# A change to a kernel

A Trainium2 kernel in raw Bass. Each change is traced through the code before it is run; then its result is given, and at the end why.

## The inputs

From the reference program:

~~~python
D_MODEL = 1024
BATCH = 1
SEQ = 512
DEPTH = 2
LRU_WIDTH = D_MODEL
LRU_BLOCKS = 8
LRU_BLOCK_W = LRU_WIDTH // LRU_BLOCKS
CONV_W = 4
LRU_C = 8.0
MLA_HEADS = 8
QK_NOPE = 128
QK_ROPE = 64
QK_HEAD = QK_NOPE + QK_ROPE
V_HEAD = D_MODEL // MLA_HEADS
Q_RANK = 256
KV_RANK = 128
ROPE_THETA = 10000.0
Q_BLOCK = 128
D_FF = -(-8 * D_MODEL // (3 * 256)) * 256
EPS = 1e-6
D_IN = LRU_WIDTH + Q_RANK + KV_RANK + QK_ROPE + 2 * D_MODEL
IN_SPLIT_POINTS = (LRU_WIDTH,
                   LRU_WIDTH + Q_RANK,
                   LRU_WIDTH + Q_RANK + KV_RANK,
                   LRU_WIDTH + Q_RANK + KV_RANK + QK_ROPE,
                   LRU_WIDTH + Q_RANK + KV_RANK + QK_ROPE + D_MODEL)
DEPTH_2 = 1
D_MIX = D_MODEL
MLSTM_WIDTH = D_MIX // 2
MLSTM_HEADS = 4
MLSTM_HEAD_DIM = MLSTM_WIDTH // MLSTM_HEADS
MLSTM_CHUNK = 64
CONV_WIDTH = 4
POOL_WIDTH = D_MIX - MLSTM_WIDTH
POOL_WINDOWS = (2, 4, 8, 16)
POOL_GROUPS = len(POOL_WINDOWS)
N_EXPERTS = 32
TOP_K = 4
def setup_inputs(seed=0):
    out = dict(first_inputs(seed))
    for name, value in second_inputs(seed + 1).items():
        if name != "x":
            out[name + "_2"] = value
    return out
def setup_inputs(seed=0):
    import zlib
    import numpy as np
    out = dict(_drawn_inputs(seed))
    spreads = {}
    factors = {'lru_ba': 8.0,
     'lru_bx': 4.388,
     'q_norm_g': 8.0,
     'kv_norm_g': 5.631,
     'ig_b_2': 64.0,
     'b_gate_2': 8.0,
     'b_up_2': 24.771,
     'b_down_2': 8.0,
     'head_norm_g_2': 2.855}
    for name, (base, spread) in spreads.items():
        noise = np.random.default_rng([zlib.crc32(name.encode()), seed]).standard_normal(out[name].shape)
        drawn = base * np.exp(spread * noise) if base else spread * noise
        out[name] = __import__('jax').numpy.asarray(drawn.astype(out[name].dtype))
    for name, factor in factors.items():
        out[name] = (out[name] * factor).astype(out[name].dtype)
    return out
~~~

## The kernel

This version passes the check below. Parts that the changes do not touch are left out, as marked.

~~~python
from contextlib import ExitStack
import numpy as np
import concourse.bass as bass
from concourse import mybir
F32 = mybir.dt.float32
F32R = mybir.dt.float32r
BF16 = mybir.dt.bfloat16
I32 = mybir.dt.int32
U32 = mybir.dt.uint32
ACT = mybir.ActivationFunctionType
ALU = mybir.AluOpType
AX = mybir.AxisListType
P = 128
D = 1024
S = 512
KD = D // P
NT = S // P
DEPTH = 2
HEADS = 8
NOPE, ROPE = 128, 64
QR, KVR = 256, 128
DFF = 2816
NF = DFF // P // 2
# ... lines 24 to 27 left out
C_GB = C_GA + D
# ... lines 29 to 32 left out
K_ID, K_J2, K_ONE = 0, 128, 256
K_INVF, K_SG, K_PH, K_E6, K_E5, K_MOD = 384, 385, 386, 387, 388, 389
# ... lines 35 to 42 stand in the diff
SLOT = 2048
class Signals:
    def __init__(self, nc, ctx, names, at):
        self.sem = {n: ctx.enter_context(nc.semaphore(n)) for n in names.split()}
        self.count = {n: 0 for n in self.sem}
        self.at, self.known = at, dict(at)
    def inc(self, name, number=None, also=(), n=1):
        self.count[name] += n
        for key in [(name, number), *also]:
            self.at[key] = (name, self.count[name])
        return self.sem[name], n
    def event(self, name, number=None):
        sem, value = self.known[name, number] if self.known else (next(iter(self.sem)), 1)
        return self.sem[sem], value
    def last(self, name):
        return self.sem[name], self.count[name]
# ... lines 59 to 65 left out
    for half in range(2):
# ... lines 67 to 78 left out
def first_groups():
    first, g = {}, 0
    for kind, i, _ in W_CHUNKS:
        first[kind, i] = g
# ... lines 83 to 87 left out
def split3(pe, out, lhi, llo, rhi, rlo, start, stop):
    pe.matmul(out, lhi, rhi, start=start, stop=False)
    pe.matmul(out, lhi, rlo, start=False, stop=False)
    return pe.matmul(out, llo, rhi, start=False, stop=stop)
# ... lines 92 to 112 left out
def layer_loads(sp, l, sg, m, W):
# ... lines 114 to 120 left out
    for n, (kind, i, _) in enumerate(CHUNKS):
# ... lines 122 to 128 left out
        raw = m["RAW"][:, slot, :]
# ... lines 130 to 135 left out
                sp.wait_ge(*sg.event("raw_used", n - RAW_SLOTS)).then_inc(sg.sem[f"raw_in{slot}"], 16)
            continue
        if kind in ("lru", "q", "ga", "gb"):
# ... lines 139 to 144 left out
        elif kind == "uq":
            parts = []
            for k in range(2):
                dst = raw[:, k * 1024:(k + 1) * 1024].rearrange("p (h n) -> p h n", h=4)
                src = w_uq[:, k, 4 * i:4 * i + 4, :]
# ... lines 150 to 159 left out
        else:
            half, j = divmod(i, KD)
            parts = [(raw[:, 0:NF * P].rearrange("p (k n) -> p k n", k=NF),
                      w_fo[:, half * NF:(half + 1) * NF, j * P:(j + 1) * P])]
        for dst, src in parts:
# ... lines 165 to 170 left out
SCALE = (NOPE + ROPE) ** -0.5
def layer_act(act, sg, m, b):
    K, X, HH = m["K"], m["X"], m["HH"]
# ... lines 174 to 188 left out
    def norm(t, eps):
        act.wait_ge(*sg.event("stat", t))
        act.activation(m["rstd"][:], b[4][:], ACT.Sqrt, bias=K[:, eps:eps + 1], scale=1.0 / D).then_inc(*sg.inc("act_root", t))
        scale, shift = (8, 0) if t == 0 else (32, 24)
# ... lines 193 to 232 left out
    for n, (kind, i, _) in enumerate(W_CHUNKS):
# ... lines 234 to 284 left out
    for h in range(-2, HEADS):
        if 0 <= h + 1 < HEADS:
            for q in Q_ORDER:
# ... lines 288 to 291 left out
                act.activation(m["P2"][:, (h + 1) % 2, P_AT[q]:P_AT[q] + w], score_bank(b, q), ACT.Exp,
                                       bias=m["nm"][:, n % 8:n % 8 + 1], scale=SCALE,
# ... lines 294 to 320 left out
    for q in range(2 * NF):
        half, j = divmod(q, NF)
# ... lines 323 to 333 left out
def layer_dve(v, sg, m, b):
    f = lambda t: t.bitcast(F32)
    K, X, HH, HL, vec, mod = m["K"], m["X"], m["HH"], m["HL"], m["vec"], m["mod"]
    fed, nw = [0], [0]
    def ada():
# ... lines 339 to 342 left out
        acc, raw = m["acc"][:, i % 2, :], m["RAW"][:, c % RAW_SLOTS, :]
# ... lines 344 to 437 left out
    for n, (kind, i, _) in enumerate(W_CHUNKS):
# ... lines 439 to 516 left out
            v.scalar_tensor_tensor(m["to"][:], m["tgb"][:, h, :], 1.0, b[7][:], ALU.add, ALU.mult).then_inc(*sg.inc("step_dve"))
# ... lines 518 to 520 left out
    def residual(kind, i, count, gain, also=()):
# ... lines 522 to 532 left out
        half, j = divmod(q, NF)
# ... lines 534 to 555 left out
def layer_pe(pe, sg, m, b):
    K, HH, HL = m["K"], m["HH"], m["HL"]
    one = K[:, K_ONE:K_ONE + P]
# ... lines 559 to 576 left out
    def dense(kind, i, xh=HH, xl=HL, norm=None):
# ... lines 578 to 613 left out
    for kind, i in (("ga", 2), ("ga", 3), ("gb", 0), ("gb", 1), ("gb", 2), ("gb", 3)):
# ... lines 615 to 621 left out
        ins = split3(pe, out[:], m["ckvh"][:, tok], m["ckvl"][:, tok], ukv_hi[:, c:c + 512], ukv_lo[:, c:c + 512], True, True)
# ... lines 623 to 685 left out
    for half in range(2):
# ... lines 687 to 704 left out
def start_program(engine, who, sg, m, b, W):
    K = m["K"]
# ... lines 707 to 718 left out
    if who == "dve":
# ... lines 720 to 750 left out
        for n, i in enumerate(ADA_DVE):
            acc, raw = m["acc"][:, n % 2, :], m["ada0"][:, i % ADA_SLOTS, :]
# ... lines 753 to 795 left out
def tensors(nc, ctx):
    m = {}
    def at(name, kib, shape, dtype=F32):
        m[name] = nc.alloc_sbuf_tensor_at(name, [shape[0], *shape[1:]], dtype, offset=BASE + int(kib * KB))
# ... lines 800 to 851 left out
    up = lambda size: (size + 31) // 32 * 32
# ... lines 853 to 864 left out
def program(nc, W, at):
    with ExitStack() as ctx:
# ... lines 867 to 870 left out
        mix = Signals(nc, ctx, MIX_SIGNALS, at.setdefault("mix", {}))
        route = Signals(nc, ctx, ROUTE_SIGNALS, at.setdefault("route", {}))
# ... lines 873 to 879 stand in the diff
        block = ctx.enter_context(nc.Block())
        def phase_end(eng, n):
            eng.drain().then_inc(arrived, 1)
            eng.wait_ge(go, n)
        def gather(sp):
            sp.wait_ge(arrived, 4)
            sp.sem_clear(arrived)
            sp.nop().then_inc(go, 1)
        def blocks(eng, who):
            eng.wait_ge(*route.event("bei"))
# ... lines 890 to 897 stand in the diff
                start_program(eng, who, start, m, b, W)
            else:
                eng.memset(m["zero"][:], 0.0)
            phase_end(eng, 1)
            with eng.Fori(0, DEPTH) as l:
# ... lines 903 to 944 left out
def constants():
    K = np.zeros((P, NK), np.float32)
# ... lines 947 to 950 left out
    K[:, K_MASK:K_MASK + P] = np.where(i[None, :] > i[:, None], -1e30, 0.0)
    half = ROPE // 2
    K[:, K_INVF] = (np.float64(10000.0) ** (-(np.arange(half) * 2) / ROPE)).astype(np.float32)[i % half]
    K[:, K_SG] = np.where((i >= 64) & (i < 96), -1.0, 1.0)
    K[:, K_PH] = np.where(i < 64, np.pi / 2, 0.0)
    K[:, K_TRI:K_TRI + P] = i[None, :] >= i[:, None]
# ... lines 957 to 964 stand in the diff
    return np.ascontiguousarray(np.asarray(v).reshape(-1, P).T)
def layer_vectors(i, l):
    parts = [i["b_ada"][l], i["conv_w"][l], i["conv_b"][l], i["lru_ba"][l], i["lru_bx"][l], i["lru_a_param"][l],
             i["q_norm_g"][l], i["kv_norm_g"][l]]
    return np.concatenate([columns(p) for p in parts], axis=1)
def block_vectors(i):
    v = np.zeros((P, NV2), np.float32)
    for at, name in ((V2_FIN, "final_norm_g"), (V2_N1, "norm1_g_2"), (V2_CW, "conv_w_2"), (V2_HN, "head_norm_g_2"),
                     (V2_PS, "pool_scale_2"), (V2_N2, "norm2_g_2")):
        c = columns(i[name])
        v[:, at:at + c.shape[1]] = c
# ... lines 976 to 992 stand in the diff
MIX_COLUMN = {"gate": 2048, "qk": 0, "v": 1024, "o": 1536, "u": 2056}
MIX_AT = {c: n for n, c in enumerate(MIX_CHUNKS)}
def mix_groups():
    first, g = {}, 0
    for c in MIX_CHUNKS:
        first[c] = g
# ... lines 999 to 1003 left out
def mix_program(engine, who, sg, m, b, W):
    f = lambda t: t.bitcast(F32)
    K, X, HH, HL, vec = m["K"], m["X"], m["HH"], m["HL"], m["vec2"]
    one = K[:, K_ONE:K_ONE + P]
    CC = len(MIX_CHUNKS)
    if who == "sp":
        sp = engine
        for dst, src in ((vec[:], W["vecs2"]), (m["tri"][:], W["consts"][:, K_TRI:K_TRI + P]),
                         (m["inv"][:], W["consts"][:, K_INV:K_INV + 16]),
                         (m["sel4"][:], W["sel4"])):
            sp.dma_start(dst, src).then_inc(*sg.inc("mix_small", also=[("small", None)], n=16))
        w_in, w_out = [W[n][0].rearrange("(k p) n -> p k n", p=P) for n in ("w_in_2", "w_out_2")]
        for n, (kind, i) in enumerate(MIX_CHUNKS):
# ... lines 1017 to 1021 left out
            src = w_out[:, :, i * 256:(i + 1) * 256] if kind == "out" else \
# ... lines 1023 to 1052 left out
        for n, (kind, i) in enumerate(MIX_CHUNKS):
# ... lines 1054 to 1111 left out
    if who == "dve":
# ... lines 1113 to 1147 left out
        for n, (kind, i) in enumerate(MIX_CHUNKS):
# ... lines 1149 to 1198 left out
            elif kind == "u":
# ... lines 1200 to 1203 left out
                for j in range(2):
# ... lines 1205 to 1209 left out
                    src = u
                    for d in range(gi + 1):
# ... lines 1212 to 1214 left out
                        src = dst
# ... lines 1216 to 1294 left out
        for n, (kind, i) in enumerate(MIX_CHUNKS):
# ... lines 1296 to 1328 left out
def mlstm_pe(pe, m, b, sg, one):
# ... lines 1330 to 1338 left out
    for h in range(MH):
        sel = m["sel4"][0:4, h * P:(h + 1) * P]
# ... lines 1341 to 1372 left out
    ins = pe.matmul(b[5 + 2 * (h % 2)][:, s * P:S], one, pm, start=(s == 0), stop=(s == 3))
# ... lines 1374 to 1398 left out
    return o
ROUTE_SIGNALS = """ro_small ro_bias ro_act ro_dve ro_pe ro_pool ro_store ro_step"""
# ... lines 1401 to 1413 stand in the diff
    def event(self, name, number=None, loop=None, back=0):
        if not self.known:
            return self.sem["mo_pe"], loop + 1
        sem, value = self.known[name, number]
        total = self.total(sem)
        return self.sem[sem], loop * total + (value + total * ((sem in MOE_SEEDED) - back))
def route_program(engine, who, sg, m, b, W, mo):
    K, X, vec = m["K"], m["X"], m["vec2"]
    one = K[:, K_ONE:K_ONE + P]
    ident = K[:, K_ID:K_ID + P]
    if who == "sp":
        sp = engine
# ... lines 1426 to 1432 stand in the diff
                sp.dma_start(m["bf"][32 * j:32 * j + 32, i * D:(i + 1) * D], W[name][0]).then_inc(*sg.inc("ro_bias", also=[("bias", None)], n=16))
        for t in range(NT):
            sp.wait_ge(*sg.event("evac", 2 * t + 1))
            sp.dma_start(W["h2tok"][t * P:(t + 1) * P, :], m["h2t"][:, t, :]).then_inc(*sg.inc("ro_store", also=[("stored", None)], n=16))
        sp.wait_ge(*sg.event("bei"))
        return
    if who == "act":
# ... lines 1440 to 1445 left out
        act.activation(m["rstdm"][:], b[4][:], ACT.Sqrt, bias=K[:, K_E5:K_E5 + 1], scale=1.0 / D).then_inc(*sg.inc("ro_act", "root", also=[("root", None)]))
        for g in range(16):
            act.wait_ge(*sg.event("tg", g))
            dst = m["h2t" if g < 8 else "x2t"][:, g % 8 // 2, (g % 2) * 512:(g % 2 + 1) * 512]
            act.activation(dst, b[g % 4][:], ACT.Copy).then_inc(*sg.inc("ro_act", ("evac", g), also=[("evac", g)]))
            if g == 7:
                act.wait_ge(*sg.event("nmx"))
                for t in range(NT):
# ... lines 1454 to 1466 stand in the diff
        for k in range(KD):
            v.scalar_tensor_tensor(m["h2T"][:, k, :], X[:, k, :], vec[:, V2_N2 + k:V2_N2 + k + 1], m["rstdm"][:],
                                        ALU.mult, ALU.mult).then_inc(*sg.inc("ro_dve", also=[("h2", k)]))
        v.wait_ge(*sg.event("logits"))
        L, mx, mi = m["L"], m["mxm"], m["mi"]
        v.tensor_copy(L[:], b[5][:, 0:P]).then_inc(*sg.inc("ro_step"))
# ... lines 1473 to 1494 left out
        v.tensor_tensor(m["M"][:], m["M"][:], oh[:, 3, :], ALU.add).then_inc(*sg.inc("ro_dve", also=[("M", None)]))
        v.wait_ge(*sg.event("ranks"))
        cnt, nb, incl, excl, be = m["cnt"][:], m["nb"][:], m["incl"][:], m["excl"][:], m["bef"][:]
# ... lines 1498 to 1517 stand in the diff
        v.tensor_copy(m["nbc"][:], b[5][0:32, 200:201]).then_inc(*sg.inc("ro_step"))
        v.wait_ge(*sg.last("ro_step"))
        v.tensor_scalar(m["cmp"][:], m["i48"][0:32, :], m["nbc"][:], None, ALU.is_ge).then_inc(*sg.inc("ro_dve", also=[("cmp", None)]))
        v.wait_ge(*sg.event("bep"))
# ... lines 1522 to 1538 stand in the diff
        ins.then_inc(*sg.inc("ro_step"))
        v.wait_ge(*sg.last("ro_step"))
        for k in range(TOP):
            for src, dst in ((sr, "bk"), (rk, "pk")):
                v.tensor_tensor(pr, oh[:, k, :], src, ALU.mult).then_inc(*sg.inc("ro_step"))
# ... lines 1544 to 1580 stand in the diff
            ins.then_inc(*sg.inc("ro_pe", also=[("sq_used", k), *([("stat", None)] if k == KD - 1 else [])]))
        pe.wait_ge(*sg.event("rsmall"))
        for t in range(NT):
            o = b[5][:, t * 32:t * 32 + 32]
            pe.matmul(o, one[0:1, :], m["brow"][:], start=True, stop=False)
# ... lines 1586 to 1588 left out
        ins.then_inc(*sg.inc("ro_pe", also=[("logits", None)]))
        def turn(g):
            src = m["h2T"] if g < 8 else X
            if g >= 4:
                pe.wait_ge(*sg.event("evac", g - 4))
            t = g % 8 // 2
            for j in range(4):
                k = (g % 2) * 4 + j
                ins = pe.transpose(b[g % 4][:, j * P:(j + 1) * P], src[:, k, t * P:(t + 1) * P], ident)
            ins.then_inc(*sg.inc("ro_pe", also=[("tg", g)]))
# ... lines 1599 to 1615 left out
        pe.matmul(b[5][:, 256:256 + NB + 1], one[0:32, :], m["cmp"][:], start=True, stop=True).then_inc(*sg.inc("ro_pe", also=[("bep", None)]))
        for g in range(8, 16):
            turn(g)
        for n in range(16):
            pe.wait_ge(*sg.event("ohp", n))
            ins = pe.matmul(b[7][:, 0:NB + 1], m["ohp"][:, n % 2, :], m["ohb"][:, n % 2, :], start=(n == 0), stop=(n == 15))
            ins.then_inc(*sg.inc("ro_pe", also=[("ohp_used", n), *([("tokens", None)] if n == 15 else [])]))
# ... lines 1623 to 1632 stand in the diff
        bf, br, bp = m["bf"], m["br"], m["bp"]
        pool.wait_ge(*sg.event("bias"))
        pool.tensor_copy(bp[:], bf[:]).then_inc(*sg.inc("ro_pool", also=[("bp", None)]))
        pool.wait_ge(*sg.last("ro_pool"))
        pool.tensor_tensor(br[:], bf[:], bp[:], ALU.subtract).then_inc(*sg.inc("ro_pool", also=[("bp", None)]))
        pool.wait_ge(*sg.last("ro_pool"))
        pool.tensor_copy(bp[32:64, :], br[32:64, :])
        pool.tensor_copy(bp[64:96, :], br[64:96, :]).then_inc(*sg.inc("ro_pool", also=[("bp", None)]))
        pool.wait_ge(*sg.last("ro_pool"))
        pool.tensor_tensor(br[64:96, :], br[64:96, :], bp[64:96, :], ALU.subtract).then_inc(*sg.inc("ro_pool", also=[("bp", None)]))
        pool.wait_ge(*sg.last("ro_pool"))
        pool.tensor_copy(bp[64:96, :], br[64:96, :]).then_inc(*sg.inc("ro_pool", also=[("bp", None)]))
        pool.wait_ge(*sg.last("ro_pool"))
# ... lines 1646 to 1817 stand in the diff
    if who == "sp":
        for t in range(NT):
            engine.wait_ge(*sg.event("done", t))
            engine.dma_start(W["out"][0, t * P:(t + 1) * P, :], m["ot"][:, t, :]).then_inc(sg.sem["fi_out"], 16)
        engine.wait_ge(sg.sem["fi_out"], 16 * NT)
# ... lines 1823 to 1834 left out
        v.wait_ge(mo.sem["mo_gain"], 16)
# ... lines 1836 to 1853 left out
SWIGLU_LIMIT, SWIGLU_ALPHA = 7.0, 1.702
def moe_tensors(at):
    at("x2t", 16, [P, NT, D])
    at("h2T", 32, [P, KD, S])
    at("sqm", 48, [P, 2, S])
    at("h2t", 48, [P, NT, D])
    at("wr", 60, [P, KD, EXPERTS])
    at("bf", 64, [96, 3 * D])
# ... lines 1862 to 1874 stand in the diff
            at(name, o / KB, shape, *dt)
            size = 4
            for n in shape[1:]:
                size *= n
# ... lines 1879 to 1902 stand in the diff
    at("fq", 184, [P, 2, D])
AS_THEY_ARE = ["x", "positions", "w_ada", "w_in", "lru_wa", "lru_wx", "w_uq", "w_ukv", "w_out", "w_ffn_in", "w_ffn_out",
# ... lines 1905 to 1914 left out
    at = {}
    for _ in range(2):
        nc = _bacc.Bacc("TRN2", target_bir_lowering=False, num_devices=1)
        W = {n: nc.dram_tensor(n, a.shape, mybir.dt.from_np(a.dtype), kind="ExternalInput").ap() for n, a in arrays.items()}
# ... lines 1919 to 1922 left out
~~~

## The check

Each version is built for the chip and then run in the instruction-level simulator with its race detector on. The run must end, and the outputs must be finite and agree with the reference within bounds. A version can fail by a data race, a semaphore race, a deadlock, NaN or inf, wrong values, a read of memory that it has not written, or a refusal by the build. The simulator fills memory that was never written with NaN and refuses most reads of bytes that still belong to an earlier tile.

## Change 1, to the kernel above

~~~diff
--- before.py
+++ after.py
@@ -35,8 +35,8 @@
 K_KEPT = 390
 K_MASK, K_TRI, K_LT = 390, 518, 646
 K_INV, K_I32, K_I48 = 774, 790, 822
-K_I128 = 872
-NK = 1000
+K_I64 = 892
+NK = 1020
 RAW_SLOTS, W_SLOTS = 4, 3
 ADA_CHUNKS = 6 * D // 256
 ADA_SLOTS = 8
@@ -873,7 +873,7 @@
         moe = LoopSignals(nc, ctx, MOE_SIGNALS, at.setdefault("moe", {}))
         final = Signals(nc, ctx, FINAL_SIGNALS, at.setdefault("final", {}))
         W = dict(W, h2tok=nc.dram_tensor("h2_by_token", (S, D), F32).ap(),
-                 ybuf=nc.dram_tensor("expert_results", ((MAXB + 1) * P, D), F32).ap())
+                 ybuf=nc.dram_tensor("expert_results", ((MAXB + 1) * BLK, D), F32).ap())
         arrived, go = [ctx.enter_context(nc.semaphore(n)) for n in ("arrived", "go")]
         zeroed = ctx.enter_context(nc.semaphore("zeroed"))
         after_mix = DEPTH + 2
@@ -890,8 +890,8 @@
             return eng.value_load(m["bei"][0:1, NB:NB + 1], min_val=1, max_val=MAXB)
         def zero_results(pool, first, count):
             with pool.Fori(0, count) as i:
-                rows = W["ybuf"][bass.ds((first + i) * P, P), :].rearrange("p (n d) -> p n d", d=P)
-                zero = m["zero"][:].rearrange("p (o d) -> p o d", o=1).broadcast_to([P, KD, P])
+                rows = W["ybuf"][bass.ds((first + i) * BLK, BLK), :].rearrange("t (h n d) -> (t h) n d", h=2, d=P)
+                zero = m["zero"][:].rearrange("p (o d) -> p o d", o=1).broadcast_to([P, NT, P])
                 pool.dma_start(rows, zero).then_inc(zeroed, 16)
         def phases_of(eng, who, layer_part, moe_part):
             if who != "pool":
@@ -957,8 +957,8 @@
     K[:, K_LT:K_LT + P] = i[:, None] < i[None, :]
     K[:, K_INV:K_INV + 16] = 1.0 / (np.arange(16) + 1)
     K[:, K_I32:K_I32 + 32] = np.arange(32)
-    K[:, K_I48:K_I48 + 50] = np.arange(50)
-    K[:, K_I128:K_I128 + P] = np.arange(P)
+    K[:, K_I48:K_I48 + 68] = np.arange(68)
+    K[:, K_I64:K_I64 + P] = np.arange(P) % BLK
     K[:, K_E6], K[:, K_E5] = 1e-6, 1e-5
     return K
 def columns(v):
@@ -976,17 +976,19 @@
     v[0:MH, V2_IG] = np.asarray(i["ig_b_2"])[0]
     v[0:MH, V2_FG] = np.asarray(i["fg_b_2"])[0]
     p = np.arange(P)
-    v[:, V2_TOK:V2_TOK + 4] = p[:, None] + P * np.arange(4)[None, :]
+    v[:, V2_TOK:V2_TOK + 4] = 2 * (p[:, None] + P * np.arange(4)[None, :])
     v[:, V2_PM] = p % EXPERTS
+    v[:, V2_HALF] = p // BLK
     return v
 def head_selectors():
     return np.repeat(np.eye(MH, dtype=np.float32), P, axis=1)
 MH, MD = 4, 128
 EXPERTS, TOP = 32, 4
-MAXB = S * TOP // P + EXPERTS
-MIN_BLOCKS = S * TOP // P
-V2_FIN, V2_N1, V2_CW, V2_HN, V2_PS, V2_N2, V2_IG, V2_FG, V2_TOK, V2_PM = 0, 8, 16, 48, 52, 56, 64, 65, 66, 70
-NV2 = 71
+BLK = 64
+MAXB = S * TOP // BLK + EXPERTS
+MIN_BLOCKS = S * TOP // BLK
+V2_FIN, V2_N1, V2_CW, V2_HN, V2_PS, V2_N2, V2_IG, V2_FG, V2_TOK, V2_PM, V2_HALF = 0, 8, 16, 48, 52, 56, 64, 65, 66, 70, 71
+NV2 = 72
 MIX_CHUNKS = ([("gate", 0)] + [("qk", i) for i in range(4)] + [("v", i) for i in range(2)]
               + [("o", i) for i in range(2)] + [("u", i) for i in range(2)] + [("out", i) for i in range(4)])
 MIX_GROUPS = {"gate": 2, "qk": 2, "v": 4, "o": 2, "u": 2, "out": 2}
@@ -1401,13 +1403,17 @@
 NB = MAXB + 1
 MOE_SLOTS = 12
 FIRST_CHUNKS = 7
-MOE_CHUNKS = [(w, f, a) for f in range(2) for w in ("gate", "up") for a in range(2)] + \
-             [("down", 0, 0), ("down", 1, 0), ("down", 0, 1), ("down", 1, 1)]
-MOE_SIGNALS = "mo_gain mo_last mo_low mo_act mo_dve mo_pe mo_idx mo_x mo_y " + " ".join(f"mo_raw{c}" for c in range(MOE_SLOTS))
-MOE_SEEDED = ("mo_low", "mo_act", "mo_dve", "mo_pe", "mo_x", "mo_y")
+MAGIC = 12582912.0
+DOWN = 1 / 128 - 1 / 2
+UP = DOWN + 63 / 64
+MOE_CHUNKS = [(w, c) for w in ("gate", "up", "down") for c in range(4)]
+MOE_SIGNALS = "mo_gain mo_last mo_act mo_dve mo_pe mo_down mo_idx mo_x mo_y " + " ".join(f"mo_raw{c}" for c in range(MOE_SLOTS))
+MOE_SEEDED = ("mo_act", "mo_dve", "mo_pe", "mo_down", "mo_x", "mo_y")
 class LoopSignals(Signals):
     def total(self, sem):
         return self.known.get(("total", sem), ("", 1))[1]
+    def value(self, name, number=None):
+        return self.known.get((name, number), ("", 1))[1]
     def close(self):
         for sem, count in self.count.items():
             self.at["total", sem] = (sem, count)
@@ -1426,7 +1432,7 @@
         for dst, src in ((m["wr"][:], W["w_router_2"][0].rearrange("(k p) e -> p k e", p=P)),
                          (m["brow"][:], W["b_router_2"]),
                          (m["lt"][:], W["consts"][:, K_LT:K_LT + P]), (m["i32"][:], W["consts"][:, K_I32:K_I32 + EXPERTS]),
-                         (m["i48"][:], W["consts"][:, K_I48:K_I48 + NB + 1]), (m["i128"][:], W["consts"][:, K_I128:K_I128 + P])):
+                         (m["i48"][:], W["consts"][:, K_I48:K_I48 + NB + 1]), (m["i64"][:], W["consts"][:, K_I64:K_I64 + P])):
             sp.dma_start(dst, src).then_inc(*sg.inc("ro_small", also=[("rsmall", None)], n=16))
         for j in range(3):
             for i, name in enumerate(("b_gate_2", "b_up_2", "b_down_2")):
@@ -1454,13 +1460,11 @@
                     ins = act.activation(m["gates"][:, 4 * t:4 * t + 4], m["mxm"][:, 8 * t:8 * t + 4], ACT.Exp,
                                          bias=m["nmx"][:, t:t + 1], accum_out=m["gs"][:, t:t + 1])
                 ins.then_inc(*sg.inc("ro_act", "gexp", also=[("gexp", None)]))
-        for half in range(2):
-            act.wait_ge(*sg.event("tx0", half))
-            act.activation(m["xTh"][:, 4 * half:4 * half + 4, :], b[7 - half][:], ACT.Copy).then_inc(*sg.inc("ro_act", also=[("x0h", half)]))
+        act.wait_ge(*sg.event("tx0"))
+        act.activation(m["xT"][:], b[7][:], ACT.Copy)
         act.drain().then_inc(mo.sem["mo_act"], mo.total("mo_act"))
     if who == "dve":
         v = engine
-        v.nop().then_inc(mo.sem["mo_low"], FIRST_CHUNKS)
         v.wait_ge(*sg.event("root"))
         v.reciprocal(m["rstdm"][:], m["rstdm"][:]).then_inc(*sg.inc("ro_step"))
         v.wait_ge(*sg.last("ro_step"))
@@ -1498,20 +1502,16 @@
         rk, rb, sr, pr = m["rk"][:], m["rb"][:], m["sr"][:], m["pr"][:]
         v.tensor_copy(m["cntc"][:], b[6][0:32, 160:161]).then_inc(*sg.inc("ro_step"))
         v.wait_ge(*sg.last("ro_step"))
-        v.tensor_scalar(m["nbc"][:], m["cntc"][:], 0.0, None, ALU.is_gt).then_inc(*sg.inc("ro_step"))
-        v.wait_ge(*sg.last("ro_step"))
-        for j in range(1, NT):
-            v.scalar_tensor_tensor(m["nbc"][:], m["cntc"][:], float(P * j), m["nbc"][:], ALU.is_gt, ALU.add).then_inc(*sg.inc("ro_step"))
-            v.wait_ge(*sg.last("ro_step"))
-        v.tensor_copy(m["nbf"][:], m["nbc"][:]).then_inc(*sg.inc("ro_dve", also=[("nbc", None)]))
+        v.tensor_scalar(m["nbc"][:], m["cntc"][:], 1.0 / BLK, UP, ALU.mult, ALU.add).then_inc(*sg.inc("ro_step"))
+        v.wait_ge(*sg.last("ro_step"))
+        v.tensor_scalar(m["nbf"][:], m["nbc"][:], MAGIC, -MAGIC, ALU.add, ALU.add).then_inc(*sg.inc("ro_dve", also=[("nbc", None)]))
         v.tensor_copy(rk, b[6][:, 0:P])
         v.tensor_copy(cnt, b[6][:, P:P + 32]).then_inc(*sg.inc("ro_step"))
         v.wait_ge(*sg.last("ro_step"))
-        v.tensor_scalar(nb, cnt, 0.0, None, ALU.is_gt).then_inc(*sg.inc("ro_step"))
-        v.wait_ge(*sg.last("ro_step"))
-        for j in range(1, NT):
-            v.scalar_tensor_tensor(nb, cnt, float(P * j), nb, ALU.is_gt, ALU.add).then_inc(*sg.inc("ro_step"))
-            v.wait_ge(*sg.last("ro_step"))
+        v.tensor_scalar(nb, cnt, 1.0 / BLK, UP, ALU.mult, ALU.add).then_inc(*sg.inc("ro_step"))
+        v.wait_ge(*sg.last("ro_step"))
+        v.tensor_scalar(nb, nb, MAGIC, -MAGIC, ALU.add, ALU.add).then_inc(*sg.inc("ro_step"))
+        v.wait_ge(*sg.last("ro_step"))
         v.tensor_tensor_scan(incl, one[:, 0:32], nb, 0.0, ALU.mult, ALU.add).then_inc(*sg.inc("ro_step"))
         v.wait_ge(*sg.last("ro_step"))
         v.wait_ge(*sg.event("inclc"))
@@ -1522,17 +1522,21 @@
         v.tensor_scalar(be, b[5][:, 256:256 + NB + 1], float(EXPERTS - 1), None, ALU.min).then_inc(*sg.inc("ro_step"))
         v.wait_ge(*sg.last("ro_step"))
         v.tensor_copy(m["bei"][:, 0:NB], be[0:1, 0:NB])
+        v.tensor_copy(m["bed"][:, 1:NB + 1], be[0:1, 0:NB])
+        v.memset(m["bed"][:, 0:1], 0)
         v.memset(m["fresh"][:, 0:1], 1)
         v.tensor_tensor(m["fresh"][:, 1:NB], be[0:1, 1:NB], be[0:1, 0:NB - 1], ALU.not_equal)
+        v.memset(m["freshd"][:, 0:1], 0)
+        v.memset(m["freshd"][:, 1:2], 1)
+        v.tensor_tensor(m["freshd"][:, 2:NB + 1], be[0:1, 1:NB], be[0:1, 0:NB - 1], ALU.not_equal)
         v.tensor_copy(m["bei"][:, NB:NB + 1], incl[0:1, 31:32]).then_inc(*sg.inc("ro_dve", also=[("bei", None)]))
         v.tensor_tensor(excl, incl, nb, ALU.subtract).then_inc(*sg.inc("ro_step"))
         v.wait_ge(*sg.last("ro_step"))
-        v.tensor_scalar(rb, rk, float(P), None, ALU.is_ge).then_inc(*sg.inc("ro_step"))
-        v.wait_ge(*sg.last("ro_step"))
-        for j in range(2, NT):
-            v.scalar_tensor_tensor(rb, rk, float(P * j), rb, ALU.is_ge, ALU.add).then_inc(*sg.inc("ro_step"))
-            v.wait_ge(*sg.last("ro_step"))
-        v.scalar_tensor_tensor(rk, rb, -float(P), rk, ALU.mult, ALU.add).then_inc(*sg.inc("ro_step"))
+        v.tensor_scalar(rb, rk, 1.0 / BLK, DOWN, ALU.mult, ALU.add).then_inc(*sg.inc("ro_step"))
+        v.wait_ge(*sg.last("ro_step"))
+        v.tensor_scalar(rb, rb, MAGIC, -MAGIC, ALU.add, ALU.add).then_inc(*sg.inc("ro_step"))
+        v.wait_ge(*sg.last("ro_step"))
+        v.scalar_tensor_tensor(rk, rb, -float(BLK), rk, ALU.mult, ALU.add).then_inc(*sg.inc("ro_step"))
         v.wait_ge(*sg.last("ro_step"))
         for t in range(NT):
             ins = v.tensor_tensor(sr[:, t * 32:t * 32 + 32], rb[:, t * 32:t * 32 + 32], excl, ALU.add)
@@ -1544,37 +1548,35 @@
                 v.wait_ge(*sg.last("ro_step"))
                 v.tensor_reduce(m[dst][:, 4 * k:4 * k + 4], pr.rearrange("p (t e) -> p t e", e=32), AX.X, ALU.add).then_inc(*sg.inc("ro_step"))
                 v.wait_ge(*sg.last("ro_step"))
-        v.scalar_tensor_tensor(m["df"][:], m["bk"][:], float(P), m["pk"][:], ALU.mult, ALU.add).then_inc(*sg.inc("ro_step"))
-        v.wait_ge(*sg.last("ro_step"))
-        v.tensor_scalar(m["dest"][:], m["df"][:], float(P), None, ALU.add)
+        v.scalar_tensor_tensor(m["df"][:], m["bk"][:], float(BLK), m["pk"][:], ALU.mult, ALU.add).then_inc(*sg.inc("ro_step"))
+        v.wait_ge(*sg.last("ro_step"))
+        v.tensor_scalar(m["dest"][:], m["df"][:], float(BLK), None, ALU.add)
         for n in range(16):
             t = n % 4
             if n >= 2:
                 v.wait_ge(*sg.event("ohp_used", n - 2))
-            v.tensor_scalar(m["ohp"][:, n % 2, :], m["i128"][:], m["pk"][:, n:n + 1], None, ALU.is_equal)
+            v.tensor_scalar(m["ohp"][:, n % 2, :], m["i64"][:], m["pk"][:, n:n + 1], None, ALU.is_equal)
             v.tensor_scalar(m["ohb"][:, n % 2, :], m["i48"][:], m["bk"][:, n:n + 1], vec[:, V2_TOK + t:V2_TOK + t + 1],
                                  ALU.is_equal, ALU.mult).then_inc(*sg.inc("ro_dve", also=[("ohp", n)]))
         v.wait_ge(*sg.event("tokens"))
-        v.tensor_copy(m["tokcol"][:], b[7][:, 0:NB + 1]).then_inc(*sg.inc("ro_dve", also=[("tokcol", None)]))
+        v.tensor_scalar(m["tokcol"][:], b[7][:, 0:NB + 1], vec[:, V2_HALF:V2_HALF + 1], None, ALU.add).then_inc(*sg.inc("ro_dve", also=[("tokcol", None)]))
         v.wait_ge(*sg.event("gexp"))
         v.reciprocal(m["gs"][:], m["gs"][:]).then_inc(*sg.inc("ro_step"))
         v.wait_ge(*sg.last("ro_step"))
         for t in range(NT):
             v.tensor_scalar(m["gates"][:, 4 * t:4 * t + 4], m["gates"][:, 4 * t:4 * t + 4], m["gs"][:, t:t + 1], None, ALU.mult)
         v.wait_ge(*sg.event("bp"))
-        v.tensor_scalar(m["pmb"][:], one[0:96, :], vec[0:96, V2_PM:V2_PM + 1], None, ALU.mult).then_inc(*sg.inc("ro_step"))
+        v.tensor_scalar(m["pmb"][:], one[0:96, 0:BLK], vec[0:96, V2_PM:V2_PM + 1], None, ALU.mult).then_inc(*sg.inc("ro_step"))
         v.wait_ge(*sg.last("ro_step"))
         v.tensor_scalar(m["sel"][:], m["pmb"][:], m["bef"][0:96, 0:1], None, ALU.is_equal)
-        v.wait_ge(*sg.event("x0"))
-        v.nop().then_inc(mo.sem["mo_low"], MOE_SLOTS - FIRST_CHUNKS)
-        for half in range(2):
-            v.wait_ge(*sg.event("x0h", half))
-            v.tensor_tensor(m["xTl"][:, 4 * half:4 * half + 4, :], b[7 - half][:].rearrange("p (k n) -> p k n", k=4),
-                            m["xTh"][:, 4 * half:4 * half + 4, :].bitcast(F32), ALU.subtract)
+        v.memset(m["seld"][:], 0.0)
+        v.wait_ge(*sg.event("tx0"))
+        v.memset(m["hh"][:], 0.0)
         v.drain().then_inc(mo.sem["mo_dve"], mo.total("mo_dve"))
     if who == "pe":
         pe = engine
-        pe.nop().then_inc(mo.sem["mo_pe"], mo.total("mo_pe"))
+        first = mo.value("used", FIRST_CHUNKS - 1)
+        pe.nop().then_inc(mo.sem["mo_pe"], first)
         for k in range(KD):
             pe.wait_ge(*sg.event("sq", k))
             ins = pe.matmul(b[4][:], one, m["sqm"][:, k % 2, :], start=(k == 0), stop=(k == KD - 1))
@@ -1623,10 +1625,12 @@
         pe.wait_ge(*sg.event("evac", 15))
         pe.wait_ge(*sg.event("tokcol"))
         pe.wait_ge(*sg.event("x0"))
-        for half in range(2):
-            for j in range(4):
-                ins = pe.transpose(b[7 - half][:, j * P:(j + 1) * P], m["xg"][:, (4 * half + j) * P:(4 * half + j + 1) * P], ident)
-            ins.then_inc(*sg.inc("ro_pe", also=[("tx0", half)]))
+        for j in range(4):
+            ins = pe.transpose(b[7][:, j * P:(j + 1) * P], m["xg"][:, j * P:(j + 1) * P], ident)
+        ins.then_inc(*sg.inc("ro_pe", also=[("tx0", None)]))
+        pe.wait_ge(*sg.event("tx0"))
+        pe.nop().then_inc(mo.sem["mo_pe"], mo.total("mo_pe") - first)
+        pe.nop().then_inc(mo.sem["mo_down"], 2 * mo.total("mo_down"))
         pe.wait_ge(*sg.event("bp"))
     if who == "pool":
         pool = engine
@@ -1646,172 +1650,152 @@
         pool.wait_ge(*sg.event("tokcol"))
         pool.wait_ge(*sg.event("stored"))
         pool.wait_ge(*sg.event("tg", 15))
-        pool.indirect_dma_start(m["xg"][:], None, W["h2tok"][:, :],
+        pool.indirect_dma_start(m["xg"][:], None, W["h2tok"].rearrange("s (h n) -> (s h) n", h=2),
                                 bass.IndirectOffsetOnAxis(m["tokcol"][:, 0:1], 0)).then_inc(mo.sem["mo_x"], 16)
         pool.wait_ge(mo.sem["mo_x"], 16)
         pool.nop().then_inc(*sg.inc("ro_pool", "x0", also=[("x0", None)]))
-        pool.wait_ge(*sg.event("tx0", 1))
+        pool.wait_ge(*sg.event("tx0"))
 def moe_sp(sp, sg, m, W, count):
-    with sp.Fori(0, count) as b:
-        e = sp.value_load(m["bei"][0:1, bass.ds(b, 1)], min_val=0, max_val=EXPERTS - 1)
-        fresh = sp.value_load(m["fresh"][0:1, bass.ds(b, 1)], min_val=0, max_val=1)
-        with sp.If(fresh == 1):
-            for c, (kind, f, a) in enumerate(MOE_CHUNKS):
-                w = W[f"w_{kind}_2"][0][e].rearrange("(k p) n -> p k n", p=P)
-                sp.wait_ge(*sg.event("raw_used", c, loop=b, back=1))
-                sp.dma_start(m["ring"][:, c, :].rearrange("p (k n) -> p k n", k=4),
-                             w[:, 4 * a:4 * a + 4, f * 512:(f + 1) * 512]).then_inc(*sg.inc(f"mo_raw{c}", also=[("raw", c)], n=16))
-        with sp.If(fresh == 0):
-            for c in range(MOE_SLOTS):
-                sp.wait_ge(*sg.event("raw_used", c, loop=b, back=1)).then_inc(sg.sem[f"mo_raw{c}"], 16)
-    sp.wait_ge(sg.sem["mo_y"], count * 16 + 32)
+    def load(c, e):
+        w = W[f"w_{MOE_CHUNKS[c][0]}_2"][0][e].rearrange("(k p) n -> p k n", p=P)
+        a = MOE_CHUNKS[c][1]
+        return sp.dma_start(m["ring"][:, c, :].rearrange("p (k n) -> p k n", k=2), w[:, 2 * a:2 * a + 2, :])
+    def loads(i, experts, fresh, chunks):
+        e = sp.value_load(m[experts][0:1, bass.ds(i, 1)], min_val=0, max_val=EXPERTS - 1)
+        new = sp.value_load(m[fresh][0:1, bass.ds(i, 1)], min_val=0, max_val=1)
+        with sp.If(new == 1):
+            for c in chunks:
+                sp.wait_ge(*sg.event("used", c, loop=i, back=1))
+                load(c, e).then_inc(*sg.inc(f"mo_raw{c}", also=[("raw", c)], n=16))
+        with sp.If(new == 0):
+            for c in chunks:
+                sp.wait_ge(*sg.event("used", c, loop=i, back=1)).then_inc(sg.sem[f"mo_raw{c}"], 16)
+    with sp.Fori(0, count) as i:
+        loads(i, "bei", "fresh", range(0, 8))
+        loads(i, "bed", "freshd", range(8, 12))
+    e = sp.value_load(m["bed"][0:1, bass.ds(count, 1)], min_val=0, max_val=EXPERTS - 1)
+    new = sp.value_load(m["freshd"][0:1, bass.ds(count, 1)], min_val=0, max_val=1)
+    with sp.If(new == 1):
+        for c in range(8, 12):
+            sp.wait_ge(*sg.event("used", c, loop=count, back=1))
+            load(c, e).then_inc(sg.sem[f"mo_raw{c}"], 16)
+    with sp.If(new == 0):
+        for c in range(8, 12):
+            sp.wait_ge(*sg.event("used", c, loop=count, back=1)).then_inc(sg.sem[f"mo_raw{c}"], 16)
+    sp.wait_ge(sg.sem["mo_y"], count * 32 + 64)
     sp.dma_start(m["gf"][:], W["normf_g_2"].rearrange("(o d) -> o d", o=1).broadcast_to([P, D])).then_inc(sg.sem["mo_gain"], 16)
 def moe_act(act, sg, m, b, W, count):
-    act.nop().then_inc(sg.sem["mo_y"], 16)
+    def store(i, h):
+        return act.dma_start(W["ybuf"][bass.ds(i * BLK, BLK), h * 512:(h + 1) * 512], m["ysb"][h * BLK:(h + 1) * BLK, :])
+    act.nop().then_inc(sg.sem["mo_y"], 32)
     with act.Fori(0, count) as i:
-        def high(c):
-            act.wait_ge(*sg.event("raw", c, loop=i))
-            act.wait_ge(*sg.event("w_used", (c - 3) % MOE_SLOTS, loop=i, back=int(c < 3)))
-            act.activation(m["mhi"][:, c % 3, :], m["ring"][:, c, :], ACT.Copy).then_inc(*sg.inc("mo_act", also=[("high", c)]))
-        def gate(f):
-            act.wait_ge(*sg.event("gc", f, loop=i))
-            act.activation(m["th"][:], m["gc"][:], ACT.Tanh, scale=SWIGLU_ALPHA / 2).then_inc(*sg.inc("mo_act", also=[("th", f)]))
-        def turned(f):
-            act.wait_ge(*sg.event("th_t", f, loop=i))
-            act.activation(m["hTh"][:, 4 * f:4 * f + 4, :], b[6][:], ACT.Copy, scale=0.5).then_inc(*sg.inc("mo_act", also=[("hTh", f)]))
-        def tokens(half):
-            act.wait_ge(*sg.event("tx", half, loop=i))
-            act.activation(m["xTh"][:, 4 * half:4 * half + 4, :], b[7][:], ACT.Copy).then_inc(*sg.inc("mo_act", also=[("xTh", half)]))
-        for c in range(3):
-            high(c)
-        for o in range(2):
-            act.wait_ge(*sg.event("y", o, loop=i, back=1))
-            act.activation(m["ysb"][:, o * 512:(o + 1) * 512], b[4 + o][:], ACT.Copy).then_inc(*sg.inc("mo_act", also=[("ycopy", o)]))
-        act.wait_ge(*sg.event("ycopy", 1, loop=i))
-        act.dma_start(W["ybuf"][bass.ds(i * P, P), :], m["ysb"][:]).then_inc(*sg.inc("mo_y", also=[("stored", None)], n=16))
-        high(3)
-        high(4)
-        gate(0)
-        for c in range(5, 9):
-            high(c)
-        gate(1)
-        turned(0)
-        high(9)
-        tokens(0)
-        high(10)
-        high(11)
-        turned(1)
-        tokens(1)
-    for o in range(2):
-        act.wait_ge(*sg.event("y", o, loop=count, back=1))
-        act.activation(m["ysb"][:, o * 512:(o + 1) * 512], b[4 + o][:], ACT.Copy).then_inc(sg.sem["mo_last"], 1)
-    act.wait_ge(sg.sem["mo_last"], 2)
-    act.dma_start(W["ybuf"][bass.ds(count * P, P), :], m["ysb"][:]).then_inc(sg.sem["mo_y"], 16)
+        act.wait_ge(*sg.event("gc", loop=i))
+        act.activation(m["th"][:], m["gc"][:], ACT.Tanh, scale=SWIGLU_ALPHA / 2).then_inc(*sg.inc("mo_act", also=[("th", None)]))
+        act.wait_ge(*sg.event("hturned", loop=i))
+        act.activation(m["hT"][:], b[6][:], ACT.Copy, scale=0.5).then_inc(*sg.inc("mo_act", also=[("hT", None)]))
+        act.wait_ge(*sg.event("u", loop=i))
+        act.activation(m["xT"][:], b[7][:], ACT.Copy).then_inc(*sg.inc("mo_act", also=[("xT", None)]))
+        act.wait_ge(*sg.event("y", loop=i))
+        act.wait_ge(*sg.event("stored", loop=i, back=1))
+        act.activation(m["ysb"][:], b[2][:], ACT.Copy).then_inc(*sg.inc("mo_act", also=[("ycopy", None)]))
+        act.wait_ge(*sg.event("ycopy", loop=i))
+        for h in range(2):
+            store(i, h).then_inc(*sg.inc("mo_y", also=[("stored", None)], n=16))
+    act.wait_ge(sg.sem["mo_last"], 1)
+    act.activation(m["hT"][:], b[6][:], ACT.Copy, scale=0.5).then_inc(sg.sem["mo_last"], 1)
+    act.wait_ge(sg.sem["mo_last"], 3)
+    act.wait_ge(*sg.event("stored", loop=count, back=1))
+    act.activation(m["ysb"][:], b[2][:], ACT.Copy).then_inc(sg.sem["mo_last"], 1)
+    act.wait_ge(sg.sem["mo_last"], 4)
+    for h in range(2):
+        store(count, h).then_inc(sg.sem["mo_y"], 16)
 def moe_dve(v, sg, m, b, count):
-    f32 = lambda t: t.bitcast(F32)
+    gc, uc, th, hh = m["gc"][:], m["uc"][:], m["th"][:], m["hh"][:]
     with v.Fori(0, count) as i:
-        def low(c):
-            v.wait_ge(*sg.event("high", c, loop=i))
-            v.tensor_tensor(m["mlo"][:, c % 3, :], m["ring"][:, c, :], f32(m["mhi"])[:, c % 3, :],
-                            ALU.subtract).then_inc(*sg.inc("mo_low", also=[("raw_used", c), ("low", c)]))
-        def gate(f):
-            v.wait_ge(*sg.event("g", f, loop=i))
-            v.tensor_scalar(m["gc"][:], b[2 * f][:], SWIGLU_LIMIT, None, ALU.min).then_inc(*sg.inc("mo_dve", also=[("gc", f)]))
-        def hidden(f):
-            gc, uc, th, hh = m["gc"][:], m["uc"][:], m["th"][:], m["hh"][:, f, :]
-            v.wait_ge(*sg.event("u", f, loop=i))
-            v.tensor_scalar(uc, b[2 * f + 1][:], SWIGLU_LIMIT, -SWIGLU_LIMIT, ALU.min, ALU.max).then_inc(*sg.inc("mo_dve", also=[("uc", f)]))
-            v.wait_ge(*sg.event("uc", f, loop=i))
-            v.scalar_tensor_tensor(uc, uc, 1.0, gc, ALU.add, ALU.mult).then_inc(*sg.inc("mo_dve", also=[("up", f)]))
-            v.wait_ge(*sg.event("up", f, loop=i))
-            v.wait_ge(*sg.event("th", f, loop=i))
-            v.scalar_tensor_tensor(hh, th, 1.0, uc, ALU.add, ALU.mult).then_inc(*sg.inc("mo_dve", also=[("hh", f)]))
-        def turned(f):
-            v.wait_ge(*sg.event("hTh", f, loop=i))
-            v.scalar_tensor_tensor(m["hTl"][:, 4 * f:4 * f + 4, :], b[6][:].rearrange("p (k n) -> p k n", k=4), 0.5, f32(m["hTh"])[:, 4 * f:4 * f + 4, :],
-                                   ALU.mult, ALU.subtract).then_inc(*sg.inc("mo_dve", also=[("hT", f)]))
-        def tokens(half):
-            v.wait_ge(*sg.event("xTh", half, loop=i))
-            v.tensor_tensor(m["xTl"][:, 4 * half:4 * half + 4, :], b[7][:].rearrange("p (k n) -> p k n", k=4), f32(m["xTh"])[:, 4 * half:4 * half + 4, :],
-                            ALU.subtract).then_inc(*sg.inc("mo_dve", also=[("xT", half)]))
-        for c in range(4):
-            low(c)
-        gate(0)
-        low(4)
-        low(5)
-        hidden(0)
-        low(6)
-        low(7)
-        gate(1)
-        low(8)
-        turned(0)
-        low(9)
-        hidden(1)
-        tokens(0)
-        low(10)
-        turned(1)
-        low(11)
-        tokens(1)
-        v.wait_ge(*sg.event("bias_used", None, loop=i))
+        v.wait_ge(*sg.event("g", loop=i))
+        v.tensor_scalar(gc, b[0][:], SWIGLU_LIMIT, None, ALU.min).then_inc(*sg.inc("mo_dve", also=[("gc", None)]))
+        v.wait_ge(*sg.event("u", loop=i))
+        v.tensor_scalar(uc, b[1][:], SWIGLU_LIMIT, -SWIGLU_LIMIT, ALU.min, ALU.max).then_inc(*sg.inc("mo_dve", also=[("uc", None)]))
         v.tensor_scalar(m["sel"][:], m["pmb"][:], m["bef"][0:96, bass.ds(i + 1, 1)], None,
                         ALU.is_equal).then_inc(*sg.inc("mo_dve", also=[("sel", None)]))
+        v.wait_ge(*sg.event("uc", loop=i))
+        v.scalar_tensor_tensor(uc, uc, 1.0, gc, ALU.add, ALU.mult).then_inc(*sg.inc("mo_dve", also=[("up", None)]))
+        v.wait_ge(*sg.event("up", loop=i))
+        v.wait_ge(*sg.event("th", loop=i))
+        v.scalar_tensor_tensor(hh, th, 1.0, uc, ALU.add, ALU.mult).then_inc(*sg.inc("mo_dve", also=[("hh", None)]))
+        v.wait_ge(*sg.event("seld_used", loop=i))
+        v.tensor_scalar(m["seld"][:], m["pmb"][:], m["bef"][0:96, bass.ds(i, 1)], None,
+                        ALU.is_equal).then_inc(*sg.inc("mo_dve", also=[("seld", None)]))
 def moe_pe(pe, sg, m, b, count):
     ident = m["K"][:, K_ID:K_ID + P]
-    with pe.Fori(0, count) as i:
-        def chunk(c, out, xh, xl, *keys):
-            kind, f, a = MOE_CHUNKS[c]
-            if a == 0:
-                ins = pe.matmul(out, m["sel"][:], m["bp"][:, {"gate": 0, "up": D, "down": 2 * D}[kind] + f * 512:][:, 0:512],
-                                start=True, stop=False)
-                if c == 9:
-                    ins.then_inc(*sg.inc("mo_pe", also=[("bias_used", None)]))
-            pe.wait_ge(*sg.event("low", c, loop=i))
-            for k in range(4):
-                w = slice(k * 512, (k + 1) * 512)
-                ins = split3(pe, out, xh[:, 4 * a + k, :], xl[:, 4 * a + k, :], m["mhi"][:, c % 3, w], m["mlo"][:, c % 3, w],
-                             False, a == 1 and k == 3)
-            ins.then_inc(*sg.inc("mo_pe", also=[("w_used", c), *keys]))
-        def turn(out, src, *keys):
-            for k in range(4):
-                ins = pe.transpose(out[:, k * P:(k + 1) * P], src[:, k * P:(k + 1) * P], ident)
-            ins.then_inc(*sg.inc("mo_pe", also=[*keys]))
+    def halves(h):
+        return slice(h * BLK, (h + 1) * BLK)
+    def bias(out, sel, w):
+        for h in range(2):
+            pe.matmul(out[halves(h), :], sel, m["bp"][:, w * D + h * 512:w * D + (h + 1) * 512], start=True, stop=False)
+    def products(c, out, xT):
+        a = MOE_CHUNKS[c][1]
+        for k in (2 * a, 2 * a + 1):
+            for h in range(2):
+                at = (k % 2) * D + h * 512
+                ins = pe.matmul(out[halves(h), :], xT[:, k % 4, halves(k // 4)], m["ring"][:, c, at:at + 512], start=False, stop=k == KD - 1)
+        return ins
+    def turn(out, src):
+        for k in range(4):
+            ins = pe.transpose(out[:, k * P:(k + 1) * P], src[:, k * P:(k + 1) * P], ident)
+        return ins
+    def gate_up(i, first=False):
+        def done(key, *keys):
+            return (sg.sem["mo_pe"], 1) if first else sg.inc("mo_pe", also=[key, *keys])
+        pe.wait_ge(*sg.event("xT", loop=i, back=1))
         pe.wait_ge(*sg.event("sel", loop=i, back=1))
-        pe.wait_ge(*sg.event("xT", 1, loop=i, back=1))
-        x, h = (m["xTh"], m["xTl"]), (m["hTh"], m["hTl"])
-        pe.wait_ge(*sg.event("gc", 0, loop=i, back=1))
-        chunk(0, b[0][:], *x)
-        chunk(1, b[0][:], *x, ("g", 0))
-        pe.wait_ge(*sg.event("uc", 0, loop=i, back=1))
-        chunk(2, b[1][:], *x)
-        chunk(3, b[1][:], *x, ("u", 0))
-        pe.wait_ge(*sg.event("gc", 1, loop=i, back=1))
-        chunk(4, b[2][:], *x)
-        chunk(5, b[2][:], *x, ("g", 1))
-        pe.wait_ge(*sg.event("hh", 0, loop=i))
-        pe.wait_ge(*sg.event("hT", 1, loop=i, back=1))
-        turn(b[6], m["hh"][:, 0, :], ("th_t", 0))
-        pe.wait_ge(*sg.event("uc", 1, loop=i, back=1))
-        chunk(6, b[3][:], *x)
-        chunk(7, b[3][:], *x, ("u", 1))
+        pe.wait_ge(*sg.event("gc", loop=i, back=1))
+        bias(b[0], m["sel"][:], 0)
+        for c in range(4):
+            pe.wait_ge(*sg.event("raw", c, loop=i))
+            products(c, b[0], m["xT"]).then_inc(*done(("used", c), *[("g", None)] * (c == 3)))
+        pe.wait_ge(*sg.event("hT", loop=i, back=1))
+        if first:
+            pe.wait_ge(*sg.event("g", loop=i))
+            pe.nop().then_inc(sg.sem["mo_pe"], 1)
+        else:
+            pe.wait_ge(*sg.event("hh", loop=i, back=1))
+            turn(b[6], m["hh"]).then_inc(*done(("hturned", None)))
         pe.wait_ge(*sg.event("gathered", loop=i))
-        turn(b[7], m["xg"][:, 0:512], ("tx", 0))
-        pe.wait_ge(*sg.event("ycopy", 1, loop=i))
-        pe.wait_ge(*sg.event("hT", 0, loop=i))
-        chunk(8, b[4][:], *h)
-        chunk(9, b[5][:], *h)
-        pe.wait_ge(*sg.event("hh", 1, loop=i))
-        turn(b[6], m["hh"][:, 1, :], ("th_t", 1))
-        pe.wait_ge(*sg.event("xT", 0, loop=i))
-        turn(b[7], m["xg"][:, 512:1024], ("tx", 1))
-        pe.wait_ge(*sg.event("hT", 1, loop=i))
-        chunk(10, b[4][:], *h, ("y", 0))
-        chunk(11, b[5][:], *h, ("y", 1))
+        turn(b[7], m["xg"]).then_inc(*done(("xturned", None)))
+        pe.wait_ge(*sg.event("uc", loop=i, back=1))
+        bias(b[1], m["sel"][:], 1)
+        for c in range(4, 8):
+            pe.wait_ge(*sg.event("raw", c, loop=i))
+            products(c, b[1], m["xT"]).then_inc(*done(("used", c), *[("u", None)] * (c == 7)))
+    gate_up(0, True)
+    with pe.Fori(1, count) as i:
+        gate_up(i)
+        pe.wait_ge(*sg.event("ycopy", loop=i, back=1))
+        pe.wait_ge(*sg.event("seld", loop=i, back=1))
+        pe.wait_ge(*sg.event("hT", loop=i))
+        bias(b[2], m["seld"][:], 2)
+        for c in range(8, 12):
+            pe.wait_ge(*sg.event("raw", c, loop=i))
+            products(c, b[2], m["hT"]).then_inc(*sg.inc("mo_down", also=[("used", c)] + [("seld_used", None)] * (c == 8) + [("y", None)] * (c == 11)))
+    pe.wait_ge(*sg.event("hh", loop=count, back=1))
+    pe.wait_ge(*sg.event("hT", loop=count, back=1))
+    turn(b[6], m["hh"]).then_inc(sg.sem["mo_last"], 1)
+    pe.wait_ge(*sg.event("ycopy", loop=count, back=1))
+    pe.wait_ge(*sg.event("seld", loop=count, back=1))
+    bias(b[2], m["seld"][:], 2)
+    pe.wait_ge(sg.sem["mo_last"], 2)
+    for c in range(8, 12):
+        pe.wait_ge(*sg.event("raw", c, loop=count))
+        ins = products(c, b[2], m["hT"])
+    ins.then_inc(sg.sem["mo_last"], 1)
 def moe_pool(pool, sg, m, W, count):
     with pool.Fori(0, count) as i:
-        pool.wait_ge(*sg.event("stored", loop=i))
+        pool.wait_ge(*sg.event("xturned", loop=i, back=1))
         pool.tensor_copy(m["idx"][:], m["tokcol"][:, bass.ds(i + 1, 1)]).then_inc(sg.sem["mo_idx"], 1)
         pool.wait_ge(sg.sem["mo_idx"], 1)
-        pool.indirect_dma_start(m["xg"][:], None, W["h2tok"][:, :], bass.IndirectOffsetOnAxis(m["idx"][:, 0:1], 0)).then_inc(*sg.inc("mo_x", also=[("gathered", None)], n=16))
+        pool.indirect_dma_start(m["xg"][:], None, W["h2tok"].rearrange("s (h n) -> (s h) n", h=2),
+                                bass.IndirectOffsetOnAxis(m["idx"][:, 0:1], 0)).then_inc(*sg.inc("mo_x", also=[("gathered", None)], n=16))
         pool.sem_clear(sg.sem["mo_idx"])
 FINAL_SIGNALS = "fi_g0 fi_g1 fi_g2 fi_g3  fi_dve fi_act fi_out fi_step"
 def final_program(engine, who, sg, m, W, mo):
@@ -1862,13 +1846,13 @@
     at("br", 76, [96, 3 * D])
     at("bp", 94, [96, 3 * D], BF16)
     for base, names in ((88, (("oh", [P, TOP, P]), ("L", [P, P]), ("M", [P, P]), ("sr", [P, P]), ("pr", [P, P]), ("rk", [P, P]),
-                              ("rb", [P, P]), ("i128", [P, P]), ("lt", [P, P]))),
+                              ("rb", [P, P]), ("i64", [P, P]), ("lt", [P, P]))),
                         (196, (("rstdm", [P, S]),)),
                         (198, (("mxm", [P, 32]), ("mi", [P, 32], U32), ("mif", [P, 32]), ("nmx", [P, 4]), ("gs", [P, 4]),
                                ("pk", [P, 16]), ("bk", [P, 16]), ("df", [P, 16]), ("dest", [P, 16], U32), ("gates", [P, 16]),
                                ("cnt", [P, 32]), ("nb", [P, 32]), ("incl", [P, 32]), ("excl", [P, 32]), ("i32", [P, 32]),
                                ("bef", [P, NB + 1]), ("bei", [1, NB + 1], I32), ("fresh", [1, NB + 1], I32), ("i48", [P, NB + 1]), ("brow", [1, 32]),
-                               ("ohp", [P, 2, P]), ("ohb", [P, 2, NB + 1]), ("tokcol", [P, NB + 1], U32), ("idx", [P, 1], U32),
+                               ("bed", [1, NB + 1], I32), ("freshd", [1, NB + 1], I32), ("tokcol", [P, NB + 1], U32), ("idx", [P, 1], U32),
                                ("fs", [P, 4])))):
         o = base * KB
         for name, shape, *dt in names:
@@ -1879,24 +1863,17 @@
             o += (size + 31) // 32 * 32
         assert o <= {88: 94, 196: 198, 198: 202.125}[base] * KB, (base, o / KB)
     at("ring", 100, [P, MOE_SLOTS, SLOT])
-    at("xg", 0, [P, D])
-    at("ysb", 0, [P, D])
-    at("xTh", 4, [P, KD, P], F32R)
-    at("xTl", 8, [P, KD, P], F32R)
-    at("hTh", 12, [P, KD, P], F32R)
-    at("hTl", 32, [P, KD, P], F32R)
-    at("gc", 36, [P, S])
-    at("th", 38, [P, S])
-    at("uc", 40, [P, S])
-    at("hh", 42, [P, 2, S])
-    at("mhi", 46, [P, 3, SLOT], F32R)
-    at("mlo", 70, [P, 3, SLOT], F32R)
+    at("ohp", 180, [P, 2, P])
+    at("ohb", 181, [P, 2, NB + 1])
+    for n, name in enumerate(("xg", "ysb", "xT", "hT", "gc", "th", "uc", "hh")):
+        at(name, 2 * n, [P, NT, P] if name in ("xT", "hT") else [P, S])
     at("cntc", 197, [32, 1])
     at("nbc", 197.125, [32, 1])
     at("nbf", 197.25, [32, 1])
     at("cmp", 197.375, [32, NB + 1])
-    at("sel", 196, [96, P], BF16)
-    at("pmb", 196.5, [96, P], BF16)
+    at("sel", 196, [96, BLK], BF16)
+    at("seld", 196.25, [96, BLK], BF16)
+    at("pmb", 196.5, [96, BLK], BF16)
     at("fy", 100, [P, 16, D])
     at("gf", 48, [P, D])
     at("ot", 168, [P, NT, D])
~~~

### Trace

1. Hunks in order.
   - Constants: `K_I64 = 892`, `NK = 1020`.
   - `ybuf` has (MAXB+1)*64 rows, and `zero_results` is reshaped to suit.
   - `V2_TOK` is doubled, `V2_HALF` is added, and MAXB = 64, MIN_BLOCKS = 32, NB = 65.
   - Chunks become 12 pieces of two 128-row tiles by 1024 columns. `mo_low` goes and `mo_down` comes.
   - Route: rounding by `MAGIC`, tables `bed` and `freshd`, a one-bank `tx0`, new seeds.
   - The five `moe_*` programs are rewritten with down one trip behind. Banks are 0 gate, 1 up, 2 down, 6 hidden transpose, 7 token transpose.
   - Tensors: `ohp`/`ohb` at 180 and 181 KiB, eight 2 KiB buffers at 0..16, and `sel`, `seld`, `pmb` 64 wide.

2. Constants. `i48` reads NB+1 = 66 columns from 822, inside the 68 written, which end at 890. `i64` reads 892..1020. `vecs2` grows from 284 to 288 bytes. If it is placed by `up`, it takes 288 either way; that allocation line is left out.

3. Does the rounding hold? UP = 0.0078125 - 0.5 + 0.984375 = 0.4921875. Count 0 gives 0.492, hence 0; 1 gives 0.508, hence 1; 64 gives 1.492, hence 1; 65 gives 1.508, hence 2. DOWN = -0.4921875: rank 63 gives 0.492, hence 0; rank 64 gives 0.508, hence 1. Adding 1.5*2^23 leaves unit spacing, and the Trainium skill gives VectorE fp32 compute ("VectorE: DVE Perf Modes"). No tie arises. The sum of ceilings stays at or below 64.

4. Space in the 198 KiB group, in bytes. `mxm`, `mi`, `mif` take 384; `nmx`, `gs` 64; `pk` to `gates` 320; `cnt` to `i32` 640; `bef`, `bei`, `fresh`, `i48` 4*288 = 1152; `brow` 128; `bed`, `freshd` 576; `tokcol` 288; `idx`, `fs` 64. The total is 3616 against 4224. `cmp` takes 264 bytes from 197.375, ending below 198. `sel` 196..196.125, `seld` 196.25..196.375 and `pmb` at 196.5 are disjoint.

5. Are the gathered rows right? `ohp[:, p]` matches `p % 64` with the position, so both halves sum 2*token, and `V2_HALF` adds p // 64. Index 2s+h picks 512 floats of `h2tok` viewed as `(s h) n`. Padding yields row 0 or 1, in bounds. After `turn`, `xT[:, k%4, halves(k//4)]` is feature tile k for 64 tokens. Chunk c holds tiles 2a and 2a+1, read at `(k % 2) * D + h * 512`. Tile 7 uses half 1, slot 3, chunk a = 3. Weights and features pair up. `hh` has the same folded layout, so down pairs as well.

6. Matmul legality: lhsT has 64 columns and output partitions are 0:64 or 64:128, both column-tile starts. Does the second `start=True` wipe the first? The skill's PSUM page clears bank times the quadrants written: quadrants 0-1, then 2-3. The open groups do not disturb one another. K=96 starts at partition 0, and each output is 512 fp32, one bank.

7. `mo_pe` per trip: used0-3 = 1..4 (g=4), hturned 5, xturned 6, used4-7 = 7..10 (u=10). Total is 10. Route seeds `used` 6 = 9, then 1 after `tx0`. `gate_up(0, True)` adds 4+1+1+4 = 10, so trip 1 starts at 20, as the formula wants. Could its `nop` overtake a matmul increment? `pe.wait_ge(*sg.event("g", loop=i))` stands before it.

8. `mo_down`: total 4, seeded 8. Trip 0 has no down; `y` at loop 0 asks 8 and `seld_used` asks 5, both met. Loop 1 asks 12 for y, reached by PE trip 1. Middle trip 20: y asks 84, and PE starts it at 8+19*4 = 84 minus nothing; this needs redoing in the next step.

9. Correction: the formula gives 20*4+4+4 = 88 for y. PE has 84 at entry and 88 after chunk 11, so the wait is exact.

10. Chunks 8-11: `freshd[0]=0` gives raw 16 with no load. Trip 1 has `freshd[1]=1` and `bed[1]=be[0]`; it waits `used` 8 at 5 (8 present), loads, raw 32. PE trip 1 asks 32. Trip 2 asks 9, which is the first real use. The tail asks count*4+1..4 and loads `bed[count]`, and PE asks count*16+16. For a repeated expert the slot is kept, and `freshd[i]` compares be[i-1] with be[i-2].

11. Overwrites in trip i.
    - `xT` is written after u(i), the last reader.
    - Bank 7 is rewritten after xT(i-1), bank 0 after gc(i-1), bank 1 after uc(i-1), bank 2 after ycopy(i-1), bank 6 after hT(i-1).
    - `hh` is written after u(i), behind the PE transpose of hh(i-1).
    - `hT` is written after hturned(i), issued behind down(i-1); the skill has matmuls complete in program order.
    - `th` waits gc(i), behind hh(i-1) in `mo_dve`.
    - `sel` follows u(i), and `seld` follows the bias matmuls through `seld_used`.

12. `xg`: route gathers block 0 and pool waits `tx0`. Trip 0 gathers block 1 after seeded xturned, and PE asks gathered = 32, with 16 seeded plus 16. The last trip gathers column count, at most 64, of 66. `idx` is rewritten after xturned(i-1), which follows the gather's completion.

13. Stores: `mo_y` is seeded 32 and adds 32 a trip. stored(i, back=1) asks 32+32i, the full count, before `ysb` changes. Block i-1 lands at rows i*64, matching `dest = df + 64`, and trip 0 writes the spare block. The last store covers count*64.., at most row 4160, the size. SP waits count*32+64. Trip 0 copies stale banks 2 and 6. Bank 2 was filled by `turn(g)` in route. Bank 6's full width comes from unseen code, and its `hT` is replaced before use.

14. Is there a circle? In trip i ACT needs y(i), PE down(i) needs hT(i), which ACT gives earlier, and seld(i-1). VectorE's seld(i) needs only chunk 8 of PE trip i. SP needs used values of trip i-1. No cycle. The tail runs `mo_last` 1, 2, 3, 4 strictly alternating, and ACT's `hT` copy waits 1.

15. Early loads: chunks 0-6 fill 100..156 KiB after `bei`, and `bp` ends at 100+. In bytes, 94 KiB + 3072*2 = 100 KiB exactly. `ohp`/`ohb` at 180..181.52 lie in slot 10, released by `mo_down` only after `tx0`, itself after `tokcol`. The `hh` memset and `xT` follow `tx0`, which follows tg 15, the last read of X.

16. Zeroing: 64 rows split into 128 partitions by 4 by 128, agreeing with the source. Its callers and counts are left out. In the first naming pass `mo.total - first` is 1-1 = 0, so a `nop` gets an increment of 0; the Trainium skill does not say whether a builder minds.

17. Weighing: no printed line yields a race, a stall or a wrong value. The riskiest new access is the ring load into slot 10 over `ohp`, closed by `pe.wait_ge(*sg.event("tx0"))` before the `mo_down` seed. What remains is the zero increment and the unseen callers of zeroing. The forecast is a pass.

Verdict before the run: it passes the check (chance of passing: 77 in 100).

### Result

The version passed the check. It also gave the right result on a Trainium2 chip.

## Why change 1 passed

A near version failed with a semaphore race:

~~~text
SemaphoreRace: PE (I-10431) increments semaphore 174:mo_pe from 14 to 15 and is not ordered after SP (I-10909)'s wait for it >= 11, which can be met by PE (I-10414) (incremented it to 11) and also by this update: on hardware the wait may pass after either.
~~~

From that version to this one (the hunks that bear on the fault; 2 others are left out):

~~~diff
--- before.py
+++ after.py
@@ -1757,4 +1757,5 @@
         pe.wait_ge(*sg.event("hT", loop=i, back=1))
         if first:
+            pe.wait_ge(*sg.event("g", loop=i))
             pe.nop().then_inc(sg.sem["mo_pe"], 1)
         else:
~~~

The easiest place to break is the stand-in for the missing transpose in `gate_up(0, True)`: `pe.nop().then_inc(sg.sem["mo_pe"], 1)`. The Trainium skill ("PSUM — Partial Sum Buffer") states the rule: the sequencer only waits for earlier instructions to be dispatched, so an increment on a `nop` can fire while a matmul is still in flight.

`mo_pe` is seeded with 9 + 1 = 10. Chunks 0 to 3 raise it to 11, 12, 13 and 14, and the `nop` makes 15. SP's trip 1 waits for chunk 0 with `("used", 0)` at `back=1`: 10 + 1 + 10·(1 − 1) = 11. Without a wait, the `nop` could supply that 11 before chunk 0's matmuls finish.

The near version's message names this pair: the update from 14 to 15 and SP's wait for >= 11, with I-10414 as the proper setter. That the 14 to 15 update is the `nop` follows from the count. If the expert changes, SP could then load ring slot 0 while PE still reads it (not run).

The added `pe.wait_ge(*sg.event("g", loop=i))` asks 0 + 4 + 10 = 14, which needs all four chunk completions. The `nop` can only make 15. The second seed and the `mo_down` seed are also on `nop`s, and the `tx0` wait stands before both.

The trace in hindsight. The forecast was right. Step 7 decided it: it asked whether the `nop` could overtake a matmul increment and quoted the wait on `g` that closes it, though without its value, 14, or SP's 11. Step 17 ranked the ring load over `ohp` as riskier; the near run shows that the `nop` was the place that broke.

Step 14 is false in "needs only chunk 8 of PE trip i": `seld` also stands on VectorE's queue behind the waits for `g`, `u`, `uc`, `up` and `th`. No cycle follows, since PE asks for `seld` with `back=1`.

The pass settles the doubt over the zero increment in the first naming pass. Steps 2, 13 and 16 leaned on left-out lines for the placement of `vecs2`, the width of bank 6 and the zeroing callers; the run found no fault there.

To carry over. When a peeled first trip replaces an engine instruction's increment by one on a `nop`, check, for each wait on that semaphore that does not count the `nop`, that the `nop` is ordered after the increments which the wait counts or after the wait itself, because the `nop` may fire before the engine's earlier increments complete. A wait on the same engine for the full count of those increments, as here, is one way.
